# A change to a kernel

A Trainium2 kernel in Tile for eight cores. Each change is traced through the code before it is run; then its result is given, and at the end why.

## The inputs

From the reference program:

~~~python
D_MODEL = 1024
BATCH = 1
SEQ = 256
DEPTH = 2
HEAD_DIM = 64
MIX_WIDTH = 768
MEM_HEADS = 4
MEM_WIDTH = MEM_HEADS * HEAD_DIM
N_MEM = 256
A_Q_HEADS = MIX_WIDTH // HEAD_DIM
A_KV_HEADS = 4
A_GROUP = A_Q_HEADS // A_KV_HEADS
WINDOW = 128
BLOCK = 128
B_HEADS = MIX_WIDTH // (2 * HEAD_DIM)
B_VDIM = 2 * HEAD_DIM
Q_BLOCK = 128
D_FF = 3584
N_EXPERTS = 8
TOP_K = 2
MOE_BLOCK = 128
EPS = 1e-6
NEG_INF = -1e30
N_EVEN = (DEPTH + 1) // 2
N_ODD = DEPTH // 2
A_QW = A_Q_HEADS * HEAD_DIM
A_KVW = A_KV_HEADS * HEAD_DIM
A_IN = A_QW + 2 * A_KVW + MEM_WIDTH
B_IN = 3 * MIX_WIDTH + MEM_WIDTH
OUT_IN = MIX_WIDTH + MEM_WIDTH
kernel_name = 'hybrid_swa_diffattn_memory_moe_encoder'
_drawn_inputs = setup_float32
def setup_float32(seed: int = 0) -> dict:
    key = jax.random.key(0)
    ks = jax.random.split(key, 20)
    f32 = jnp.float32
    def w(k, shape, fan_in):
        return jax.random.normal(k, shape, f32) * fan_in ** -0.5
    x = jax.random.normal(ks[0], (BATCH, SEQ, D_MODEL), f32)
    mem = jax.random.normal(ks[1], (BATCH, N_MEM, D_MODEL), f32)
    norm_g = 1.0 + 0.05 * jax.random.normal(ks[2], (DEPTH, 4, D_MODEL), f32)
    mem_norm_g = 1.0 + 0.05 * jax.random.normal(ks[3], (D_MODEL,), f32)
    w_mem_kv = w(ks[4], (D_MODEL, 2 * MEM_WIDTH), D_MODEL)
    a_w_in = w(ks[5], (N_EVEN, D_MODEL, A_IN), D_MODEL)
    a_sink = 0.5 * jax.random.normal(ks[6], (N_EVEN, A_Q_HEADS), f32)
    a_w_out = w(ks[7], (N_EVEN, OUT_IN, D_MODEL), OUT_IN)
    b_w_in = w(ks[8], (N_ODD, D_MODEL, B_IN), D_MODEL)
    b_lambda = 0.1 * jax.random.normal(ks[9], (N_ODD, 4, HEAD_DIM), f32)
    b_subln_g = 1.0 + 0.05 * jax.random.normal(ks[10], (N_ODD, B_VDIM), f32)
    b_w_out = w(ks[11], (N_ODD, OUT_IN, D_MODEL), OUT_IN)
    ffn_w_gate = w(ks[12], (N_EVEN, D_MODEL, D_FF), D_MODEL)
    ffn_w_up = w(ks[13], (N_EVEN, D_MODEL, D_FF), D_MODEL)
    ffn_w_down = w(ks[14], (N_EVEN, D_FF, D_MODEL), D_FF)
    moe_w_router = w(ks[15], (N_ODD, D_MODEL, N_EXPERTS), D_MODEL)
    moe_w_gate = w(ks[16], (N_ODD, N_EXPERTS, D_MODEL, D_FF), D_MODEL)
    moe_w_up = w(ks[17], (N_ODD, N_EXPERTS, D_MODEL, D_FF), D_MODEL)
    moe_w_down = w(ks[18], (N_ODD, N_EXPERTS, D_FF, D_MODEL), D_FF)
    return {'x': x, 'mem': mem, 'norm_g': norm_g, 'mem_norm_g': mem_norm_g, 'w_mem_kv': w_mem_kv,
            'a_w_in': a_w_in, 'a_sink': a_sink, 'a_w_out': a_w_out,
            'b_w_in': b_w_in, 'b_lambda': b_lambda, 'b_subln_g': b_subln_g, 'b_w_out': b_w_out,
            'ffn_w_gate': ffn_w_gate, 'ffn_w_up': ffn_w_up, 'ffn_w_down': ffn_w_down,
            'moe_w_router': moe_w_router, 'moe_w_gate': moe_w_gate, 'moe_w_up': moe_w_up, 'moe_w_down': moe_w_down}
def setup_float32(seed=0):
    import zlib
    import numpy as np
    out = dict(_drawn_inputs(seed))
    spreads = {}
    factors = {}
    for name, (base, spread) in spreads.items():
        noise = np.random.default_rng([zlib.crc32(name.encode()), seed]).standard_normal(out[name].shape)
        drawn = base * np.exp(spread * noise) if base else spread * noise
        out[name] = jnp.asarray(drawn.astype(out[name].dtype))
    for name, factor in factors.items():
        out[name] = (out[name] * factor).astype(out[name].dtype)
    return out
def setup_inputs():
    return {k: jnp.asarray(v).astype(jnp.bfloat16) for k, v in setup_float32(0).items()}
~~~

## The kernel

This version passes the check below. Parts that the changes do not touch are left out, as marked.

~~~python
import math
import numpy as np
from concourse import bass, mybir
from concourse import dve_ops
from concourse.masks import make_identity
F32 = mybir.dt.float32
BF = mybir.dt.bfloat16
HF = mybir.dt.float16
ACT = mybir.ActivationFunctionType
ALU = mybir.AluOpType
AX = mybir.AxisListType
ds = bass.ds
G8 = [list(range(8))]
EPS = 1e-6
CORE = ("core_a", "core_b", "hbm")
def input_shard_spec():
    return {
        "ffn_w_gate": (None, None, CORE),
        "ffn_w_up": (None, None, CORE),
        "ffn_w_down": (None, CORE, None),
        "b_w_out": (None, CORE, None),
        "moe_w_gate": (None, None, None, CORE),
        "moe_w_up": (None, None, None, CORE),
        "moe_w_down": (None, None, CORE, None),
    }
# ... lines 26 to 38 left out
    ct = np.zeros((8, 128, 8), np.float32)
# ... lines 40 to 46 left out
def kernel(tc, ins, outs):
    nc = tc.nc
    out = outs[0]
    V, S, P, T, SY = nc.vector, nc.scalar, nc.gpsimd, nc.tensor, nc.sync
# ... lines 51 to 56 left out
    ET = mybir.EngineType
    with ExitStack() as es:
        cst = es.enter_context(tc.sbuf_pool(name="cst", bufs=1))
        sb = es.enter_context(tc.sbuf_pool(name="sb", bufs=1))
        wp = es.enter_context(tc.sbuf_pool(name="wp", bufs=NBUF))
        psp = es.enter_context(tc.psum_pool(name="psp", bufs=1))
        es.enter_context(tc.manual_schedule(engines={ET.PE, ET.SP, ET.Activation, ET.DVE, ET.Pool}))
        def ps(tag, shape, dt=F32):
            return psp.tile(shape, dt, name=f"ps_{tag}", tag=f"bank{tag}")
        def t(shape, dt, name, tag=None, pool=None, bufs=None):
            kw = {}
            if tag:
                kw["tag"] = tag
            if bufs:
                kw["bufs"] = bufs
            return (pool or sb).tile(shape, dt, name=name, **kw)
        def dep(inst, on):
            tc.add_manual_dep(inst.ins, on.ins.name, mybir.DependencyInfo(mybir.DependencyClass.Sync, mybir.DependencyReason.DATA), reason="pace")
        x_v = ins["x"][0].rearrange("(b p) d -> p b d", p=128)
        m_v = ins["mem"][0].rearrange("(b p) d -> p b d", p=128)
        xt = t([128, 2, 1024], BF, "xt", "A")
        mt = t([128, 2, 1024], BF, "mt", "B")
        gst = t([80, 128], BF, "gst", pool=cst)
        SY.dma_start(out=xt[:, 0, :], in_=x_v[:, 0, :])
        S.dma_start(out=gst[0:64, :], in_=ins["norm_g"][:, :, :].rearrange("l n (c p) -> (l n c) p", p=128))
        SY.dma_start(out=xt[:, 1, :], in_=x_v[:, 1, :])
        S.dma_start(out=gst[64:72, :], in_=ins["mem_norm_g"][:].rearrange("(c p) -> c p", p=128))
        S.dma_start(out=gst[72:73, :], in_=ins["b_subln_g"][:, :])
        S.preload_act_table_set("natural_log_exp_and_others")
        pid = nc.partition_id()
        grp = pid // 2
        blk = pid % 2
        aw = ins["a_w_in"][0].rearrange("(c p) f -> p c f", p=128)
        wa = t([128, 8, 384], BF, "wa", "W6")
        wv = t([128, 8, 64], BF, "wv")
        SY.dma_start(out=wa[:, :, 0:192], in_=aw[:, :, ds(grp * 192, 192)])
        SY.dma_start(out=wa[:, :, 256:320], in_=aw[:, :, ds(grp * 64 + 768, 64)])
        SY.dma_start(out=wa[:, :, 192:256], in_=aw[:, :, ds(grp * 64 + 1280, 64)])
        ct = t([128, 8], F32, "ct", pool=cst)
        SY.dma_start(out=ct[:], in_=ct_d[ds(pid, 1), :, :].rearrange("o p f -> (o p) f"))
        d0 = t([128, 256], BF, "d0", pool=cst)
        SY.dma_start(out=d0[:], in_=dist0_d[ds(blk, 1), :, :].rearrange("o p f -> (o p) f"))
        sinkb = t([128, 3], BF, "sinkb", pool=cst)
        SY.dma_start(out=sinkb[:], in_=ins["a_sink"][:, ds(grp * 3, 3)].partition_broadcast(128).rearrange("p o f -> p (o f)"))
        SY.dma_start(out=mt[:, 0, :], in_=m_v[:, 0, :])
        SY.dma_start(out=mt[:, 1, :], in_=m_v[:, 1, :])
        SY.dma_start(out=wv[:], in_=aw[:, :, ds(grp * 64 + 1024, 64)])
        mw = ins["w_mem_kv"].rearrange("(c p) f -> p c f", p=128)
        wmk = t([128, 8, 64], BF, "wmk")
        wmv = t([128, 8, 64], BF, "wmv")
        SY.dma_start(out=wmk[:], in_=mw[:, :, ds(grp * 64, 64)])
        SY.dma_start(out=wmv[:], in_=mw[:, :, ds(grp * 64 + 256, 64)])
        wo = t([128, 2, 1024], BF, "wo", "G")
        SY.dma_start(out=wo[:, 0, :], in_=ins["a_w_out"][0, ds(grp * 192, 128), :])
        SY.dma_start(out=wo[0:64, 1, :], in_=ins["a_w_out"][0, ds(grp * 192 + 128, 64), :])
        SY.dma_start(out=wo[64:128, 1, :], in_=ins["a_w_out"][0, ds(grp * 64 + 768, 64), :])
        d1 = t([128, 2, 256], BF, "d1", pool=cst)
        SY.dma_start(out=d1[:], in_=dist1_d[:, :, :])
        lamb = t([128, 4, 64], BF, "lamb", pool=cst)
        SY.dma_start(out=lamb[:], in_=ins["b_lambda"][0].partition_broadcast(128))
        stream = []
        pads = []
        def zero_pads():
            while pads:
                P.memset(pads.pop()[64:128, 3, :], 0.0)
        def piece(dst, src):
            stream.append((dst, src))
        def feed(n, after=None):
            for _ in range(n):
                if not stream:
                    return
                d, s_ = stream.pop(0)
                i = SY.dma_start(out=d, in_=s_)
                if after is not None:
                    dep(i, after)
                    after = None
        def gu_view(w):
            return w.rearrange("(c p) f -> p c f", p=128)
        def queue_expert(g, u, d, fill=False):
            wt = wp.tile([128, 8, 896], BF, name="wgu", tag="gu")
            wd = wp.tile([128, 4, 1024], BF, name="wdn", tag="wd")
            if fill:
                piece(wd[64:128, 3, :], d[384:448, :])
            else:
                pads.append(wd)
            for o, w in ((0, g), (448, u)):
                for hf in range(2):
                    piece(wt[:, 4 * hf:4 * hf + 4, o:o + 448], gu_view(w)[:, 4 * hf:4 * hf + 4, :])
            piece(wd[0:64, 3, :], d[384:448, :])
            piece(wd[:, 0:2, :], d[0:256, :].rearrange("(k p) d -> p k d", p=128))
            piece(wd[:, 2, :], d[256:384, :])
            return wt, wd
        fw, fwd = queue_expert(ins["ffn_w_gate"][0], ins["ffn_w_up"][0], ins["ffn_w_down"][0])
        feed(7)
        bw = ins["b_w_in"][0].rearrange("(c p) f -> p c f", p=128)
        ismem = pid // 6
        midx = (pid - 6) * ismem
        wm1 = t([128, 8, 256], BF, "wm1", "H0")
        mcol = nc.snap(midx * 128, min_val=0, max_val=128)
        piece(wm1[:, :, 0:128], mw[:, :, ds(mcol, 128)])
        piece(wm1[:, :, 128:256], mw[:, :, ds(mcol + 256, 128)])
        wb = t([128, 8, 384], BF, "wb", "W6")
        hidx = nc.snap(pid * (1 - ismem) * 128, min_val=0, max_val=640)
        piece(wb[:, :, 0:128], bw[:, :, ds(nc.snap(pid * 128 + ismem * 1536, min_val=0, max_val=2432), 128)])
        piece(wb[:, :, 128:256], bw[:, :, ds(hidx + 768, 128)])
        piece(wb[:, :, 256:384], bw[:, :, ds(hidx + 1536, 128)])
        wbo = t([128, 1024], BF, "wbo")
        piece(wbo[:], ins["b_w_out"][0])
        wr = t([128, 8, 8], BF, "wr", pool=cst)
        piece(wr[:], ins["moe_w_router"][0].rearrange("(c p) e -> p c e", p=128))
        gw, uw, dw = ins["moe_w_gate"][0], ins["moe_w_up"][0], ins["moe_w_down"][0]
        experts = [queue_expert(gw[e], uw[e], dw[e]) for e in range(NPRE - 1)]
        ident = t([128, 128], BF, "ident", pool=cst)
        make_identity(nc, ident[:])
        onesf = t([128, 128], F32, "onesf", pool=cst)
        P.memset(onesf[:], 1.0)
        epst = t([128, 1], F32, "epst", pool=cst)
        P.memset(epst[:], EPS)
        identh = t([128, 128], HF, "identh", pool=cst)
        P.tensor_copy(identh[:], ident[:])
        wz = t([128, 512], BF, "wz", pool=cst)
        V.memset(wz[:], 0.0)
        onesb = t([128, 128], BF, "onesb", pool=cst)
        V.memset(onesb[:], 1.0 / 1024)
        ones128 = t([128, 128], BF, "ones128", pool=cst)
        V.memset(ones128[:], 1.0 / 128)
        def warm(n, bank, cols=512):
            if n <= 0:
                return
            w = ps(bank, [128, 512])
            for i in range(n):
                T.matmul(w[:, 0:cols], onesb[:], wz[:, 0:cols], start=True, stop=True)
        warm(W0, 7)
        gps = ps(0, [128, 80], BF)
        T.transpose(gps[:, 0:73], gst[0:73, :], ident[0:73, 0:73])
        gT = t([128, 80], F32, "gT", pool=cst)
        V.tensor_copy(gT[:, 0:73], gps[:, 0:73])
        def gcols(l, n):
            return gT[:, (l * 4 + n) * 8:(l * 4 + n) * 8 + 8]
        scr = t([128, 1024], BF, "scr", "H2")
        ss = t([128, 4], F32, "ss", pool=cst)
        rs = t([128, 4], F32, "rs", pool=cst)
        xgT = t([128, 8, 256], HF, "xgT", "C")
        mgT = t([128, 8, 256], HF, "mgT", "D")
        xres = t([128, 8, 2, 16], F32, "xres")
        def stats(src, i, col):
            S.activation(scr[:], src[:, i, :], ACT.Square, accum_out=ss[:, col:col + 1])
        def trans(src, i, dst, gc, bank, res):
            tp = ps(bank, [128, 8, 128], BF)
            for c in range(8):
                T.transpose(tp[:, c, :], src[:, i, c * 128:(c + 1) * 128], ident[:])
            if gc is None:
                V.tensor_copy(dst[:, :, i * 128:(i + 1) * 128], tp[:])
            else:
                V.tensor_tensor(dst[:, :, i * 128:(i + 1) * 128], tp[:], gc.unsqueeze(2).to_broadcast([128, 8, 128]), ALU.mult)
            if res:
                V.tensor_copy(xres[:, :, i, :], tp[:, :, ds(pid * 16, 16)])
        def rstd(dst, src, scale, n=128):
            S.activation(dst, src, ACT.Ln, bias=epst[0:n, 0:1], scale=scale)
            S.activation(dst, dst, ACT.Exp, scale=-0.5)
        rB = t([128, 2, 256], F32, "rB")
        dg = t([128, 2, 128], F32, "dg", "dgx")
        def rbcast(s_, bank):
            rps = ps(bank, [128, 256])
            for i in range(2):
                V.tensor_scalar(dg[:, i, :], ident[:], rs[:, 2 * s_ + i:2 * s_ + i + 1], None, ALU.mult)
                T.matmul(rps[:, i * 128:(i + 1) * 128], onesf[:], dg[:, i, :], start=True, stop=True)
            V.tensor_copy(rB[:, s_, :], rps[:])
        stats(xt, 0, 0)
        stats(xt, 1, 1)
        trans(xt, 0, xgT, gcols(0, 0), 2, True)
        trans(xt, 1, xgT, gcols(0, 0), 3, True)
        rstd(rs[:, 0:2], ss[:, 0:2], 1.0 / 1024)
        warm(W1, 7)
        qps = ps(6, [128, 2, 128])
        def qproj(j):
            for c in range(8):
                T.matmul(qps[:, j, :], wa[:, c, j * 128:(j + 1) * 128], xgT[:, c, ds(blk * 128, 128)], start=(c == 0), stop=(c == 7))
        qproj(0)
        rbcast(0, 1)
        stats(mt, 0, 2)
        stats(mt, 1, 3)
        V.tensor_copy(wa[:, :, 320:384], wa[:, :, 256:320])
        bias0 = t([128, 4, 256], F32, "bias0", "F")
        P.memset(bias0[:, 3, :], 0.0)
        nsink = t([128, 4], F32, "nsink", pool=cst)
        P.memset(nsink[:], 1.0e30)
        P.tensor_scalar(nsink[:, 0:3], sinkb[:], -1.0, None, ALU.mult)
        for h in range(3):
            P.tensor_scalar(bias0[:, h, :], d0[:], ct[:, h:h + 1], None, ALU.mult)
        st = t([128, 4, 257], F32, "st", "E")
        P.tensor_copy(st[:, :, 256], nsink[:])
        wmks = t([128, 8, 64], HF, "wmks", "km")
        wmvs = t([128, 8, 64], HF, "wmvs")
        gmem = gT[:, 64:72]
        P.tensor_tensor(wmks[:], wmk[:], gmem.unsqueeze(2).to_broadcast([128, 8, 64]), ALU.mult)
        P.tensor_tensor(wmvs[:], wmv[:], gmem.unsqueeze(2).to_broadcast([128, 8, 64]), ALU.mult)
        zero_pads()
        kps = ps(7, [128, 256])
        for c in range(8):
            T.matmul(kps[:], wa[:, c, 256:384], xgT[:, c, :], start=(c == 0), stop=(c == 7))
        qproj(1)
        kT = t([128, 256], HF, "kT", "kk")
        V.tensor_tensor(kT[:], kps[:], rB[:, 0, :], ALU.mult)
        qT = t([128, 2, 128], HF, "qT", "qq")
        rq = rB[:, 0, ds(blk * 128, 128)]
        V.scalar_tensor_tensor(qT[:], qps[:], 0.125, rq.unsqueeze(1).to_broadcast([128, 2, 128]), ALU.mult, ALU.mult)
        trans(mt, 0, mgT, None, 2, False)
        spA = ps(4, [128, 2, 256])
        spB = ps(5, [128, 2, 256])
        T.matmul(spA[:, 0, :], qT[0:64, 0, :], kT[0:64, :], start=True, stop=True)
        T.matmul(spB[:, 0, :], qT[64:128, 0, :], kT[64:128, :], start=True, stop=True)
        T.matmul(spA[:, 1, :], qT[0:64, 1, :], kT[0:64, :], start=True, stop=True)
        heads = [spA[:, 0, :], spB[:, 0, :], spA[:, 1, :], spB[:, 1, :]]
        nmx = t([128, 4], F32, "nmx")
        sm = t([128, 4], F32, "sm")
        rd = t([128, 4], F32, "rd")
        pe = t([128, 4, 258], HF, "pe", "H3")
        dgr = t([128, 4, 128], HF, "dgr", "dgx")
        pT = t([128, 4, 2, 128], HF, "pT", "P2")
        def scores(n, bias, st_, st2, pe_, nm_, sm_, src, init):
            V.custom_op(dve_ops.TENSOR_TENSOR_REDUCE_ADD_MIN, out=st_, in0=src, in1=bias, s0=init, s1=-1.0, accum_out=nm_)
            S.activation(pe_, st2, ACT.Exp, scale=-1.0, bias=nm_, accum_out=sm_)
        def score0(h):
            scores(h, bias0[:, h, :], st[:, h, 0:256], st[:, h, :], pe[:, h, 0:257], nmx[:, h:h + 1], sm[:, h:h + 1], heads[h], nsink[:, h:h + 1])
        rstd(rs[:, 2:4], ss[:, 2:4], 1.0 / 1024)
        score0(0)
        trans(mt, 1, mgT, None, 3, False)
        rbcast(1, 1)
        score0(1)
        score0(2)
        mkps = ps(7, [128, 256])
        for c in range(8):
            T.matmul(mkps[64:128, :], wmks[:, c, :], mgT[:, c, :], start=(c == 0), stop=(c == 7))
        mkT = t([128, 256], HF, "mkT", "mm")
        V.tensor_tensor(mkT[64:128, :], mkps[64:128, :], rB[64:128, 1, :], ALU.mult)
        T.matmul(spB[:, 1, :], qT[64:128, 1, :], mkT[64:128, :], start=True, stop=True)
        score0(3)
        vps = ps(6, [128, 2, 64])
        for i in range(2):
            for c in range(8):
                T.matmul(vps[:, i, :], xgT[:, c, i * 128:(i + 1) * 128], wv[:, c, :], start=(c == 0), stop=(c == 7))
        vt = t([128, 2, 64], HF, "vt")
        for i in range(2):
            S.activation(vt[:, i, :], vps[:, i, :], ACT.Copy, scale=rs[:, i:i + 1])
        def norm_t(hp):
            V.reciprocal(rd[:, 2 * hp:2 * hp + 2], sm[:, 2 * hp:2 * hp + 2])
            for h in (2 * hp, 2 * hp + 1):
                V.tensor_scalar(dgr[:, h, :], identh[:], rd[:, h:h + 1], None, ALU.mult)
            ptp = ps(2 + hp, [128, 2, 2, 128])
            for hh in range(2):
                for kb in range(2):
                    T.matmul(ptp[:, hh, kb, :], pe[:, hp * 2 + hh, kb * 128:(kb + 1) * 128], dgr[:, hp * 2 + hh, :], start=True, stop=True)
            return ptp
        ptp = norm_t(0)
        S.copy(pT[:, 0:2], ptp[:])
        mvps = ps(6, [128, 2, 64])
        for i in range(2):
            for c in range(8):
                T.matmul(mvps[:, i, :], mgT[:, c, i * 128:(i + 1) * 128], wmvs[:, c, :], start=(c == 0), stop=(c == 7))
        mvt = t([128, 2, 64], HF, "mvt")
        for i in range(2):
            S.activation(mvt[:, i, :], mvps[:, i, :], ACT.Copy, scale=rs[:, 2 + i:3 + i])
        ptp = norm_t(1)
        S.copy(pT[:, 2], ptp[:, 0])
        V.tensor_copy(pT[:, 3], ptp[:, 1])
        ops0 = ps(4, [128, 2, 128])
        for h in range(4):
            lo = (h % 2) * 64
            for kb in range(2):
                lhs = vt[:, kb, :] if h < 3 else mvt[:, kb, :]
                T.matmul(ops0[lo:lo + 64, h // 2, :], lhs, pT[:, h, kb, :], start=(kb == 0), stop=(kb == 1))
        mixT = t([128, 2, 128], HF, "mixT", "mx")
        V.tensor_copy(mixT[:], ops0[:])
        osend = t([128, 8, 8, 16], HF, "osend", "K1")
        for half in range(2):
            op = ps(6 + half, [128, 4, 128])
            for cc in range(4):
                c = half * 4 + cc
                for k in range(2):
                    T.matmul(op[:, cc, :], wo[:, k, c * 128:(c + 1) * 128], mixT[:, k, :], start=(k == 0), stop=(k == 1))
            dst = osend[:, :, half * 4:half * 4 + 4, :].rearrange("p s c t -> p c s t")
            src = op[:].rearrange("p c (s t) -> p c s t", s=8)
            fl = (V.tensor_copy if half == 0 else S.copy)(dst, src)
        orecv = t([128, 8, 8, 16], HF, "orecv", "H1")
        def exchange(pairs, **pat):
            with tc.collective(replica_groups=G8, shared_outs=[d for d, _ in pairs], sems=len(pairs)) as cc:
                ns = [cc.remote_dma_broadcast_einops(d, s_, remote_sem=cc.sems[i], **pat) for i, (d, s_) in enumerate(pairs)]
                for i, (d, _) in enumerate(pairs):
                    cc.wait_inc(cc.sems[i], ns[i], acquire=[d])
        def a2a(dst, src):
            exchange([(dst[:, :, 4 * h:4 * h + 4, :].rearrange("p r c n -> p r (c n)"), src[:, :, 4 * h:4 * h + 4, :].rearrange("p r c n -> p r (c n)"))
                      for h in range(2)], rearrange="R p S f -> S p R f")
        def allgather(dst, src):
            exchange([(dst[:, :, 4 * h:4 * h + 4, :].rearrange("p r c n -> p r (c n)"), src[:, 4 * h:4 * h + 4].rearrange("p c b t -> p (c b t)"))
                      for h in range(2)], repeat="R p f -> S p R f")
        a2a(orecv, osend)
        feed(NF1)
        feed(NF2, fl)
        warm(4, 7)
        lscr = t([128, 2, 64], F32, "lscr", pool=cst)
        lsum = t([128, 2], F32, "lsum", pool=cst)
        for i in range(2):
            V.tensor_tensor(lscr[:, i, :], lamb[:, 2 * i, :], lamb[:, 2 * i + 1, :], ALU.mult)
            V.reduce_sum(lsum[:, i:i + 1], lscr[:, i, :], axis=AX.X)
        S.activation(lsum[:], lsum[:], ACT.Exp)
        lam_init = 0.8 - 0.6 * math.exp(-0.3)
        nlam = t([128, 1], F32, "nlam", pool=cst)
        V.tensor_tensor(nlam[:], lsum[:, 1:2], lsum[:, 0:1], ALU.subtract)
        V.tensor_scalar(nlam[:], nlam[:], lam_init, ct[:, 4:5], ALU.subtract, ALU.mult)
        hf = t([128, 1], F32, "hf", pool=cst)
        V.tensor_scalar(hf[:], ct[:, 4:5], -0.5, None, ALU.mult)
        gsub = t([128, 1], F32, "gsub", pool=cst)
        V.tensor_scalar(gsub[:], gT[:, 72:73], 1.0 - lam_init, ct[:, 4:5], ALU.mult, ALU.mult)
        V.tensor_tensor(gsub[:], gsub[:], ct[:, 5:6], ALU.add)
        def rms_stat(src_cbt, nm):
            sq = t([128, 8, 2, 16], BF, f"sq{nm}", "sq", bufs=2)
            S.activation(sq[:], src_cbt, ACT.Square)
            warm(WS, 7)
            mp = ps(1, [128, 32])
            for c in range(8):
                T.matmul(mp[:], onesb[:], sq[:, c, :, :].rearrange("p b t -> p (b t)"), start=(c == 0), stop=(c == 7))
            r = t([128, 32], F32, f"r{nm}", "rr", bufs=2)
            rstd(r[:], mp[:], 1.0)
            return r[:].rearrange("p (b t) -> p b t", b=2).unsqueeze(1).to_broadcast([128, 8, 2, 16])
        def gbc(l, n):
            return gcols(l, n).unsqueeze(2).unsqueeze(3).to_broadcast([128, 8, 2, 16])
        def post_norm(o_cbt, l, n, xin, nm, dt=F32):
            u = t([128, 8, 2, 16], F32, f"u{nm}", "u", bufs=2)
            V.tensor_tensor(u[:], o_cbt, gbc(l, n), ALU.mult)
            r = rms_stat(o_cbt, nm)
            warm(WP, 7)
            V.tensor_tensor(u[:], u[:], r, ALU.mult)
            xo = t([128, 8, 2, 16], dt, f"x{nm}", "xo" if dt == F32 else "h4b", bufs=3 if dt == F32 else 1)
            V.tensor_tensor(xo[:], u[:], xin[:], ALU.add)
            return xo
        def pre_norm(xin, l, n, nm, dt=HF):
            r = rms_stat(xin[:], nm)
            warm(WQ, 7)
            u = t([128, 8, 2, 16], F32, f"u{nm}", "u", bufs=2)
            V.tensor_tensor(u[:], xin[:], gbc(l, n), ALU.mult)
            h = t([128, 8, 2, 16], dt, f"h{nm}", "h", bufs=2)
            return h, V.tensor_tensor(h[:], u[:], r, ALU.mult), u, r
        o1 = ps(0, [128, 8, 2, 16])
        for h in range(2):
            for g in range(4):
                last = T.matmul(o1[:, 4 * h:4 * h + 4].rearrange("p c b t -> p b c t"), identh[:],
                                orecv[:, 2 * g:2 * g + 2, 4 * h:4 * h + 4, :], start=(g == 0), stop=(g == 3))
        x1 = post_norm(o1[:], 0, 1, xres, "1")
        h1, hi, _, _ = pre_norm(x1, 0, 2, "2")
        S.preload_act_table_set("silu_and_others")
        wm1s = t([128, 8, 256], HF, "wm1s", "H3")
        V.tensor_tensor(wm1s[:], wm1[:], gmem.unsqueeze(2).to_broadcast([128, 8, 256]), ALU.mult)
        hT = t([128, 8, 8, 32], HF, "hT", "C")
        allgather(hT, h1)
        feed(NF3, hi)
        warm(WX, 7)
        def sw_mul(hid, sg, pa, k):
            pass
        hid = t([128, 4, 256], HF, "hid", "K1")
        V.memset(hid[64:128, 3, :], 0.0)
        sg = t([128, 4, 256], F32, "sg", "A")
        big = t([128, 8, 8, 32], HF, "fsend", "B")
        fb = [ps(2 + i, [128, 2, 256]) for i in range(4)]
        def blkp(j):
            return fb[j // 2][:, j % 2, :]
        first = None
        for h in range(2):
            for j in (3, 0, 4, 6):
                for c in range(4 * h, 4 * h + 4):
                    mm = T.matmul(blkp(j), fw[:, c, j * 128:(j + 1) * 128], hT[:, :, c, :], start=(c == 0), stop=(c == 7))
                if first is None:
                    first = mm
        for j in (3, 0, 4, 1, 5, 2):
            if j in (1, 5, 2):
                for c in range(8):
                    T.matmul(blkp(j), fw[:, c, j * 128:(j + 1) * 128], hT[:, :, c, :], start=(c == 0), stop=(c == 7))
            if j < 4:
                n = 64 if j == 3 else 128
                S.activation(sg[0:n, j, :], blkp(j)[0:n], ACT.Silu)
                if j == 3:
                    V.tensor_tensor(hid[0:64, 3, :], blkp(6)[64:128], sg[0:64, 3, :], ALU.mult)
                if j == 2:
                    V.tensor_tensor(hid[0:64, 2, :], blkp(5)[64:128], sg[0:64, 2, :], ALU.mult)
                    V.tensor_tensor(hid[64:128, 2, :], blkp(6)[0:64], sg[64:128, 2, :], ALU.mult)
            else:
                k = j - 4
                V.tensor_tensor(hid[0:64, k, :], blkp(3 + k)[64:128], sg[0:64, k, :], ALU.mult)
                V.tensor_tensor(hid[64:128, k, :], blkp(4 + k)[0:64], sg[64:128, k, :], ALU.mult)
        S.preload_act_table_set("natural_log_exp_and_others")
        def down_out(get_lhs, rhs_of_k, ks, send, banks):
            pts = [ps(b, [128, 2, 256]) for b in banks]
            def mms(cp, kl):
                for ci in range(2):
                    for k in kl:
                        T.matmul(pts[cp][:, ci, :], get_lhs(k, cp * 2 + ci), rhs_of_k(k), start=(ci == 0 and k == ks[0]), stop=(ci == 1 and k == ks[-1]))
# ... lines 453 to 455 left out
            for cp in range(4):
                mms(cp, ks[-1:] if cp < 2 else ks)
                dst = send[:, :, cp * 2:cp * 2 + 2, :].rearrange("p s c n -> p c s n")
                src = pts[cp][:].rearrange("p c (s n) -> p c s n", s=8)
                last = (V.tensor_copy if cp % 2 == 0 else S.copy)(dst, src)
            return last
        fl = down_out(lambda k, c: fwd[:, k, c * 128:(c + 1) * 128], lambda k: hid[:, k, :], [3, 0, 1, 2], big, (6, 0, 2, 3))
        frecv = t([128, 8, 8, 32], HF, "frecv", "F")
        a2a(frecv, big)
        experts.append(queue_expert(gw[NPRE - 1], uw[NPRE - 1], dw[NPRE - 1]))
        zero_pads()
        feed(NF4, fl)
        km = t([128, 256], F32, "km", "km")
        vm = t([128, 2, 2, 128], F32, "vm", "H2")
        P.memset(vm[:], 0.0)
        kmp = ps(4, [128, 256])
        for c in range(8):
            T.matmul(kmp[:], wm1s[:, c, 0:128], mgT[:, c, :], start=(c == 0), stop=(c == 7))
        V.scalar_tensor_tensor(km[:], kmp[:], ct[:, 5:6], rB[:, 1, :], ALU.mult, ALU.mult)
        vmp = ps(5, [128, 2, 128])
        for i in range(2):
            for c in range(8):
                T.matmul(vmp[:, i, :], mgT[:, c, i * 128:(i + 1) * 128], wm1s[:, c, 128:256], start=(c == 0), stop=(c == 7))
        for i in range(2):
            for a in range(2):
                V.tensor_scalar(vm[:, a, i, a * 64:a * 64 + 64], vmp[:, i, a * 64:a * 64 + 64], rs[:, 2 + i:3 + i], ct[:, 5:6], ALU.mult, ALU.mult)
        bias1 = t([128, 2, 256], F32, "bias1", pool=cst)
        P.tensor_scalar(bias1[:], d1[:], ct[:, 3:4], None, ALU.mult)
        warm(WX, 7)
        def sum8(recv, tag):
            o = ps(tag, [128, 8, 2, 16])
            for h in range(2):
                for r in range(8):
                    last = T.matmul(o[:, 4 * h:4 * h + 4].rearrange("p c b t -> p (c b t)"), identh[:],
                                    recv[:, r, 4 * h:4 * h + 4, :].rearrange("p c n -> p (c n)"), start=(r == 0), stop=(r == 7))
            return o, last
        f1, last = sum8(frecv, 0)
        x2 = post_norm(f1[:], 0, 3, x1, "3")
# ... lines 494 to 496 left out
        feed(NF5, hi)
        warm(WX, 7)
        q1p = ps(4, [128, 256])
        k1p = ps(5, [128, 256])
        v1t = ps(6, [128, 256])
        for h in range(2):
            for i, o in enumerate((q1p, k1p, v1t)):
                for c in range(4 * h, 4 * h + 4):
                    mm = T.matmul(o[:], wb[:, c, i * 128:(i + 1) * 128], hT1[:, :, c, :], start=(c == 0), stop=(c == 7))
        q1 = t([128, 256], HF, "q1", "qq")
        S.activation(q1[:], q1p[:], ACT.Copy, scale=0.125)
        k1 = t([128, 256], HF, "k1", "kk")
        V.scalar_tensor_tensor(k1[:], k1p[:], ct[:, 4:5], km[:], ALU.mult, ALU.add)
        s1 = [ps(2 + a, [128, 2, 256]) for a in range(2)]
        for qb in range(2):
# ... lines 512 to 533 left out
        def norm1(qb):
            for a in range(2):
                i = qb * 2 + a
                V.reciprocal(rd1[:, i:i + 1], sm1[:, i:i + 1])
                V.tensor_scalar(dgr1[:, i, :], identh[:], rd1[:, i:i + 1], None, ALU.mult)
                for kb in range(2):
                    T.matmul(tps[qb][:, a, kb, :], pe1[:, qb, a, kb * 128:(kb + 1) * 128], dgr1[:, qb * 2 + a, :], start=True, stop=True)
# ... lines 541 to 574 left out
        P.affine_select(out=tri[:, 0, :], in_=tri[:, 0, :], compare_op=ALU.is_gt, fill=0.0, base=0, pattern=[[1, 128]], channel_multiplier=-1)
# ... lines 576 to 608 left out
        tp = ps(3, [32, 8, 128], HF)
# ... lines 610 to 624 left out
        hall = t([128, 2, 1032], HF, "hall", "F")
        def gather_rows(dst, src):
            exchange([(dst[:, b, :], src[b * 16:(b + 1) * 16, :]) for b in range(2)], repeat="R t f -> S (R t) f")
        gather_rows(hall, row)
# ... lines 629 to 633 left out
        def zero_gt():
            gt_ = [ps(i, [128, 4, 128]) for i in range(4)]
            for g in gt_:
                T.matmul(g[:].rearrange("p a b -> p (a b)"), onesb[:], wz[:], start=True, stop=True)
            return gt_
        gt0 = zero_gt()
        M = t([128, 2, 8], F32, "M")
# ... lines 641 to 644 left out
        mm = T.matmul(rk[:, 0, :], tri[:, 0, :], Mb[:, 0, :], start=True, stop=True)
# ... lines 646 to 660 left out
        def overflow():
            over.append(nc.values_load(mxi[0:1, 0:1], min_val=0, max_val=256))
        def moe_pass(off, first):
# ... lines 664 to 668 left out
            def onehots(e):
                for b in range(2):
                    (V if e < 2 else P).tensor_scalar(pm[:, b, e, :], io[:, off:off + 128], rks[:, b, e:e + 1], M[:, b, e:e + 1], ALU.is_equal, ALU.mult)
            def gather(e):
                for hf in range(2):
                    pt = gt[(e % 2) * 2 + hf]
                    for ci in range(4):
                        for b in range(2):
                            c = hf * 4 + ci
                            T.matmul(pt[:, ci, :].shape_from_register(srs[e]), hall[:, b, c * 128:(c + 1) * 128],
                                     pm[:, b, e, :].shape_from_register(srs[e]), start=(b == 0), stop=(b == 1))
                    (V.tensor_copy if hf == 0 else S.copy)(xes[e // 2][:, e % 2, hf * 4:hf * 4 + 4, :], pt[:])
            def ctrans(e):
                pc = ps(7 if e % 2 else 4, [128, 257])
                for b in range(2):
                    T.matmul(pc[:, b * 128:(b + 1) * 128], pm[:, b, e, :], ident[:], start=(b == 0), stop=False)
                for b in range(2):
                    T.matmul(pc[:, 256:257], pm[:, b, e, :], hall[:, b, 1024 + e:1025 + e], start=False, stop=(b == 1))
                V.tensor_copy(gs[:, e:e + 1], pc[:, 256:257])
                S.copy(cT[:, e].rearrange("p b t -> p (b t)"), pc[:, 0:256])
# ... lines 689 to 704 left out
            def down(e, wd):
                ys = t([128, 2, 512], HF, "ys", "ys", bufs=2)
                for hf in range(2):
                    yd = ps(7 if hf else 4, [128, 512])
                    for k in range(4):
                        T.matmul(yd[:], hids[e][:, k, :], wd[:, k, hf * 512:(hf + 1) * 512], start=(k == 0), stop=(k == 3))
                    if hf == 0:
                        V.tensor_scalar(ys[:, hf, :], yd[:], gs[:, e:e + 1], None, ALU.mult)
                    else:
                        S.activation(ys[:, hf, :], yd[:], ACT.Copy, scale=gs[:, e:e + 1])
                yss[e] = ys
            def comb(e):
                if e == 0:
                    for i in range(4):
                        yp[i] = ps(i, [128, 2, 8, 32])
                for c in range(8):
                    T.matmul(yp[c // 2][:, c % 2], yss[e][:, c // 4, (c % 4) * 128:(c % 4 + 1) * 128], cT[:, e].rearrange("p b t -> p (b t)"),
                             start=(e == 0 and c % 2 == 0), stop=(e == 7 and c % 2 == 1))
            W = dict(enumerate(experts)) if first else {}
            def need(e):
                if e < 8 and e not in W:
                    W[e] = queue_expert(gw[e], uw[e], dw[e], True)
                    feed(200)
            def ahead(e):
                if first and e + NPRE < 8:
                    W[e + NPRE] = queue_expert(gw[e + NPRE], uw[e + NPRE], dw[e + NPRE], True)
                    feed(200)
# ... lines 732 to 773 left out
            for i in range(4):
                for b in range(2):
                    dst = ysend[:, :, 2 * i:2 * i + 2, b * 16:(b + 1) * 16].rearrange("p s c t -> p c s t")
                    src = yp[i][:].rearrange("p c x y -> p c (x y)")[:, :, b * 128:(b + 1) * 128].rearrange("p c (s t) -> p c s t", s=8)
                    if first:
                        (V.tensor_copy if i % 2 == 0 else S.copy)(dst, src)
                    else:
                        V.tensor_tensor(dst, src, dst, ALU.add)
        moe_pass(0, True)
        if FALLBACK:
            with tc.If(over[0] > 128):
                moe_pass(128, False)
                warm(ALIGN, 4)
        S.preload_act_table_set("natural_log_exp_and_others")
        yrecv = t([128, 8, 8, 32], HF, "yrecv", "D")
        a2a(yrecv, ysend)
        m1, _ = sum8(yrecv, 0)
        xb = post_norm(m1[:], 1, 3, x3, "7", BF)
        tp = ps(2, [32, 8, 128], BF)
        for c in range(8):
            T.transpose(tp[:, c, :], xb[:, c, :, :].rearrange("p b t -> p (b t)"), ident[:])
        orow = t([32, 1024], BF, "orow", "K1")
        V.tensor_copy(orow[:, 0:512], tp[:, 0:4].rearrange("p c d -> p (c d)"))
        S.copy(orow[:, 512:1024], tp[:, 4:8].rearrange("p c d -> p (c d)"))
        ga = t([128, 2, 1024], BF, "ga", "G")
        gather_rows(ga, orow)
        for b in range(2):
            SY.dma_start(out=out[0, b * 128:(b + 1) * 128, :], in_=ga[:, b, :])
NBUF, NPRE = 5, 5
W0, W1, WX, WS, WP, WQ, WH = 0, 0, 8, 2, 7, 4, 4
NF1, NF2, NF3, NF4, NF5, NF6 = 1, 6, 9, 7, 10, 9
FALLBACK = True
ALIGN = 40
~~~

## The check

Each version is built for the chip and then run in the instruction-level simulator with its race detector on. The run must end, and the outputs must be finite and agree with the reference within bounds. A version can fail by a data race, a semaphore race, a deadlock, NaN or inf, wrong values, a read of memory that it has not written, or a refusal by the build. The simulator fills memory that was never written with NaN and refuses most reads of bytes that still belong to an earlier tile. Tile gives a tile its slot at its first write; tiles of one tag take their slots in the order in which the code first writes them, while other ready work may be reordered; a deadlock over slots is found when the kernel is built.

## Change 1, to the kernel above

~~~diff
--- before.py
+++ after.py
@@ -87,25 +87,28 @@
         grp = pid // 2
         blk = pid % 2
         aw = ins["a_w_in"][0].rearrange("(c p) f -> p c f", p=128)
-        wa = t([128, 8, 384], BF, "wa", "W6")
+        wa = t([128, 8, 448], BF, "wa", "W6")
         wv = t([128, 8, 64], BF, "wv")
-        SY.dma_start(out=wa[:, :, 0:192], in_=aw[:, :, ds(grp * 192, 192)])
+        SY.dma_start(out=wa[:, :, 0:256], in_=aw[:, :, ds(grp * 192, 256)])
         SY.dma_start(out=wa[:, :, 256:320], in_=aw[:, :, ds(grp * 64 + 768, 64)])
-        SY.dma_start(out=wa[:, :, 192:256], in_=aw[:, :, ds(grp * 64 + 1280, 64)])
+        SY.dma_start(out=wa[:, :, 384:448], in_=aw[:, :, ds(grp * 64 + 1280, 64)])
+        SY.dma_start(out=mt[:, 0, :], in_=m_v[:, 0, :])
+        SY.dma_start(out=mt[:, 1, :], in_=m_v[:, 1, :])
         ct = t([128, 8], F32, "ct", pool=cst)
         SY.dma_start(out=ct[:], in_=ct_d[ds(pid, 1), :, :].rearrange("o p f -> (o p) f"))
         d0 = t([128, 256], BF, "d0", pool=cst)
         SY.dma_start(out=d0[:], in_=dist0_d[ds(blk, 1), :, :].rearrange("o p f -> (o p) f"))
         sinkb = t([128, 3], BF, "sinkb", pool=cst)
         SY.dma_start(out=sinkb[:], in_=ins["a_sink"][:, ds(grp * 3, 3)].partition_broadcast(128).rearrange("p o f -> p (o f)"))
-        SY.dma_start(out=mt[:, 0, :], in_=m_v[:, 0, :])
-        SY.dma_start(out=mt[:, 1, :], in_=m_v[:, 1, :])
-        SY.dma_start(out=wv[:], in_=aw[:, :, ds(grp * 64 + 1024, 64)])
         mw = ins["w_mem_kv"].rearrange("(c p) f -> p c f", p=128)
         wmk = t([128, 8, 64], BF, "wmk")
         wmv = t([128, 8, 64], BF, "wmv")
         SY.dma_start(out=wmk[:], in_=mw[:, :, ds(grp * 64, 64)])
+        SY.dma_start(out=wv[:], in_=aw[:, :, ds(grp * 64 + 1024, 64)])
         SY.dma_start(out=wmv[:], in_=mw[:, :, ds(grp * 64 + 256, 64)])
+        xown = t([32, 1024], BF, "xown")
+        for b in range(2):
+            SY.dma_start(out=xown[b * 16:(b + 1) * 16, :], in_=ins["x"][0, ds(b * 128 + pid * 16, 16), :])
         wo = t([128, 2, 1024], BF, "wo", "G")
         SY.dma_start(out=wo[:, 0, :], in_=ins["a_w_out"][0, ds(grp * 192, 128), :])
         SY.dma_start(out=wo[0:64, 1, :], in_=ins["a_w_out"][0, ds(grp * 192 + 128, 64), :])
@@ -168,8 +171,6 @@
         experts = [queue_expert(gw[e], uw[e], dw[e]) for e in range(NPRE - 1)]
         ident = t([128, 128], BF, "ident", pool=cst)
         make_identity(nc, ident[:])
-        onesf = t([128, 128], F32, "onesf", pool=cst)
-        P.memset(onesf[:], 1.0)
         epst = t([128, 1], F32, "epst", pool=cst)
         P.memset(epst[:], EPS)
         identh = t([128, 128], HF, "identh", pool=cst)
@@ -186,11 +187,12 @@
             w = ps(bank, [128, 512])
             for i in range(n):
                 T.matmul(w[:, 0:cols], onesb[:], wz[:, 0:cols], start=True, stop=True)
+        gps = ps(0, [128, 80], BF)
         warm(W0, 7)
-        gps = ps(0, [128, 80], BF)
         T.transpose(gps[:, 0:73], gst[0:73, :], ident[0:73, 0:73])
         gT = t([128, 80], F32, "gT", pool=cst)
         V.tensor_copy(gT[:, 0:73], gps[:, 0:73])
+        warm(W1, 7)
         def gcols(l, n):
             return gT[:, (l * 4 + n) * 8:(l * 4 + n) * 8 + 8]
         scr = t([128, 1024], BF, "scr", "H2")
@@ -199,44 +201,50 @@
         xgT = t([128, 8, 256], HF, "xgT", "C")
         mgT = t([128, 8, 256], HF, "mgT", "D")
         xres = t([128, 8, 2, 16], F32, "xres")
-        def stats(src, i, col):
-            S.activation(scr[:], src[:, i, :], ACT.Square, accum_out=ss[:, col:col + 1])
-        def trans(src, i, dst, gc, bank, res):
-            tp = ps(bank, [128, 8, 128], BF)
-            for c in range(8):
-                T.transpose(tp[:, c, :], src[:, i, c * 128:(c + 1) * 128], ident[:])
-            if gc is None:
-                V.tensor_copy(dst[:, :, i * 128:(i + 1) * 128], tp[:])
-            else:
-                V.tensor_tensor(dst[:, :, i * 128:(i + 1) * 128], tp[:], gc.unsqueeze(2).to_broadcast([128, 8, 128]), ALU.mult)
-            if res:
-                V.tensor_copy(xres[:, :, i, :], tp[:, :, ds(pid * 16, 16)])
         def rstd(dst, src, scale, n=128):
             S.activation(dst, src, ACT.Ln, bias=epst[0:n, 0:1], scale=scale)
             S.activation(dst, dst, ACT.Exp, scale=-0.5)
-        rB = t([128, 2, 256], F32, "rB")
-        dg = t([128, 2, 128], F32, "dg", "dgx")
-        def rbcast(s_, bank):
-            rps = ps(bank, [128, 256])
-            for i in range(2):
-                V.tensor_scalar(dg[:, i, :], ident[:], rs[:, 2 * s_ + i:2 * s_ + i + 1], None, ALU.mult)
-                T.matmul(rps[:, i * 128:(i + 1) * 128], onesf[:], dg[:, i, :], start=True, stop=True)
-            V.tensor_copy(rB[:, s_, :], rps[:])
+        dg = t([128, 4, 128], HF, "dg", "dgx")
+        def stats(src, i, col):
+            S.activation(scr[:], src[:, i, :], ACT.Square, accum_out=ss[:, col:col + 1])
+            rstd(rs[:, col:col + 1], ss[:, col:col + 1], 1.0 / 1024)
+        def diag(col):
+            V.tensor_scalar(dg[:, col, :], identh[:], rs[:, col:col + 1], None, ALU.mult)
+        def trans(src, i, col, banks):
+            tps_ = [ps(b, [128, 4, 128]) for b in banks]
+            for c in range(8):
+                T.matmul(tps_[c // 4][:, c % 4, :], src[:, i, c * 128:(c + 1) * 128], dg[:, col, :], start=(c % 4 == 0), stop=(c % 4 == 3))
+            return tps_
+        def evac(tp, dst, i, h, gc, eng):
+            if eng is V:
+                V.tensor_tensor(dst[:, 4 * h:4 * h + 4, i * 128:(i + 1) * 128], tp[:], gc[:, 4 * h:4 * h + 4].unsqueeze(2).to_broadcast([128, 4, 128]), ALU.mult)
+            else:
+                for c in range(4):
+                    S.activation(dst[:, 4 * h + c, i * 128:(i + 1) * 128], tp[:, c, :], ACT.Copy, scale=gc[:, 4 * h + c:4 * h + c + 1])
+        gmem = gT[:, 64:72]
+        P.tensor_copy(wa[:, :, 320:384], wa[:, :, 256:320])
+        P.tensor_copy(wa[:, :, 192:256], wa[:, :, 384:448])
         stats(xt, 0, 0)
         stats(xt, 1, 1)
-        trans(xt, 0, xgT, gcols(0, 0), 2, True)
-        trans(xt, 1, xgT, gcols(0, 0), 3, True)
-        rstd(rs[:, 0:2], ss[:, 0:2], 1.0 / 1024)
-        warm(W1, 7)
-        qps = ps(6, [128, 2, 128])
-        def qproj(j):
-            for c in range(8):
-                T.matmul(qps[:, j, :], wa[:, c, j * 128:(j + 1) * 128], xgT[:, c, ds(blk * 128, 128)], start=(c == 0), stop=(c == 7))
-        qproj(0)
-        rbcast(0, 1)
+        diag(0)
+        tx = trans(xt, 0, 0, (2, 3))
+        evac(tx[0], xgT, 0, 0, gcols(0, 0), V)
+        diag(1)
+        evac(tx[1], xgT, 0, 1, gcols(0, 0), V)
+        tx = trans(xt, 1, 1, (0, 1))
+        evac(tx[0], xgT, 1, 0, gcols(0, 0), V)
+        evac(tx[1], xgT, 1, 1, gcols(0, 0), S)
         stats(mt, 0, 2)
         stats(mt, 1, 3)
-        V.tensor_copy(wa[:, :, 320:384], wa[:, :, 256:320])
+        warm(W2, 7)
+        qps = ps(6, [128, 2, 128])
+        kps = ps(7, [128, 256])
+        for c in range(8):
+            T.matmul(qps[:, 0, :], wa[:, c, 0:128], xgT[:, c, ds(blk * 128, 128)], start=(c == 0), stop=False)
+        for c in range(8):
+            T.matmul(kps[:], wa[:, c, 256:384], xgT[:, c, :], start=(c == 0), stop=(c == 7))
+        for c in range(8):
+            T.matmul(qps[:, 1, :], wa[:, c, 128:256], xgT[:, c, ds(blk * 128, 128)], start=False, stop=(c == 7))
         bias0 = t([128, 4, 256], F32, "bias0", "F")
         P.memset(bias0[:, 3, :], 0.0)
         nsink = t([128, 4], F32, "nsink", pool=cst)
@@ -246,22 +254,11 @@
             P.tensor_scalar(bias0[:, h, :], d0[:], ct[:, h:h + 1], None, ALU.mult)
         st = t([128, 4, 257], F32, "st", "E")
         P.tensor_copy(st[:, :, 256], nsink[:])
-        wmks = t([128, 8, 64], HF, "wmks", "km")
-        wmvs = t([128, 8, 64], HF, "wmvs")
-        gmem = gT[:, 64:72]
-        P.tensor_tensor(wmks[:], wmk[:], gmem.unsqueeze(2).to_broadcast([128, 8, 64]), ALU.mult)
-        P.tensor_tensor(wmvs[:], wmv[:], gmem.unsqueeze(2).to_broadcast([128, 8, 64]), ALU.mult)
         zero_pads()
-        kps = ps(7, [128, 256])
-        for c in range(8):
-            T.matmul(kps[:], wa[:, c, 256:384], xgT[:, c, :], start=(c == 0), stop=(c == 7))
-        qproj(1)
         kT = t([128, 256], HF, "kT", "kk")
-        V.tensor_tensor(kT[:], kps[:], rB[:, 0, :], ALU.mult)
+        V.tensor_copy(kT[:], kps[:])
         qT = t([128, 2, 128], HF, "qT", "qq")
-        rq = rB[:, 0, ds(blk * 128, 128)]
-        V.scalar_tensor_tensor(qT[:], qps[:], 0.125, rq.unsqueeze(1).to_broadcast([128, 2, 128]), ALU.mult, ALU.mult)
-        trans(mt, 0, mgT, None, 2, False)
+        S.activation(qT[:], qps[:], ACT.Copy, scale=0.125)
         spA = ps(4, [128, 2, 256])
         spB = ps(5, [128, 2, 256])
         T.matmul(spA[:, 0, :], qT[0:64, 0, :], kT[0:64, :], start=True, stop=True)
@@ -279,26 +276,30 @@
             S.activation(pe_, st2, ACT.Exp, scale=-1.0, bias=nm_, accum_out=sm_)
         def score0(h):
             scores(h, bias0[:, h, :], st[:, h, 0:256], st[:, h, :], pe[:, h, 0:257], nmx[:, h:h + 1], sm[:, h:h + 1], heads[h], nsink[:, h:h + 1])
-        rstd(rs[:, 2:4], ss[:, 2:4], 1.0 / 1024)
+        diag(2)
+        tm0 = trans(mt, 0, 2, (2, 3))
         score0(0)
-        trans(mt, 1, mgT, None, 3, False)
-        rbcast(1, 1)
+        diag(3)
+        tm1 = trans(mt, 1, 3, (0, 1))
         score0(1)
         score0(2)
-        mkps = ps(7, [128, 256])
-        for c in range(8):
-            T.matmul(mkps[64:128, :], wmks[:, c, :], mgT[:, c, :], start=(c == 0), stop=(c == 7))
-        mkT = t([128, 256], HF, "mkT", "mm")
-        V.tensor_tensor(mkT[64:128, :], mkps[64:128, :], rB[64:128, 1, :], ALU.mult)
-        T.matmul(spB[:, 1, :], qT[64:128, 1, :], mkT[64:128, :], start=True, stop=True)
-        score0(3)
+        evac(tm0[0], mgT, 0, 0, gmem, V)
+        evac(tm0[1], mgT, 0, 1, gmem, V)
+        evac(tm1[0], mgT, 1, 0, gmem, V)
+        evac(tm1[1], mgT, 1, 1, gmem, S)
         vps = ps(6, [128, 2, 64])
         for i in range(2):
             for c in range(8):
                 T.matmul(vps[:, i, :], xgT[:, c, i * 128:(i + 1) * 128], wv[:, c, :], start=(c == 0), stop=(c == 7))
         vt = t([128, 2, 64], HF, "vt")
-        for i in range(2):
-            S.activation(vt[:, i, :], vps[:, i, :], ACT.Copy, scale=rs[:, i:i + 1])
+        mkps = ps(7, [128, 256])
+        for c in range(8):
+            T.matmul(mkps[64:128, :], wmk[:, c, :], mgT[:, c, :], start=(c == 0), stop=(c == 7))
+        mkT = t([128, 256], HF, "mkT", "mm")
+        V.tensor_copy(mkT[64:128, :], mkps[64:128, :])
+        T.matmul(spB[:, 1, :], qT[64:128, 1, :], mkT[64:128, :], start=True, stop=True)
+        score0(3)
+        S.copy(vt[:], vps[:])
         def norm_t(hp):
             V.reciprocal(rd[:, 2 * hp:2 * hp + 2], sm[:, 2 * hp:2 * hp + 2])
             for h in (2 * hp, 2 * hp + 1):
@@ -313,10 +314,9 @@
         mvps = ps(6, [128, 2, 64])
         for i in range(2):
             for c in range(8):
-                T.matmul(mvps[:, i, :], mgT[:, c, i * 128:(i + 1) * 128], wmvs[:, c, :], start=(c == 0), stop=(c == 7))
+                T.matmul(mvps[:, i, :], mgT[:, c, i * 128:(i + 1) * 128], wmv[:, c, :], start=(c == 0), stop=(c == 7))
         mvt = t([128, 2, 64], HF, "mvt")
-        for i in range(2):
-            S.activation(mvt[:, i, :], mvps[:, i, :], ACT.Copy, scale=rs[:, 2 + i:3 + i])
+        S.copy(mvt[:], mvps[:])
         ptp = norm_t(1)
         S.copy(pT[:, 2], ptp[:, 0])
         V.tensor_copy(pT[:, 3], ptp[:, 1])
@@ -351,6 +351,10 @@
             exchange([(dst[:, :, 4 * h:4 * h + 4, :].rearrange("p r c n -> p r (c n)"), src[:, 4 * h:4 * h + 4].rearrange("p c b t -> p (c b t)"))
                       for h in range(2)], repeat="R p f -> S p R f")
         a2a(orecv, osend)
+        xtp = ps(5, [128, 8, 32], BF)
+        for c in range(8):
+            T.transpose(xtp[:, c, :], xown[:, c * 128:(c + 1) * 128], ident[0:32, 0:32])
+        V.tensor_copy(xres[:].rearrange("p c b t -> p c (b t)"), xtp[:])
         feed(NF1)
         feed(NF2, fl)
         warm(4, 7)
@@ -405,12 +409,22 @@
         x1 = post_norm(o1[:], 0, 1, xres, "1")
         h1, hi, _, _ = pre_norm(x1, 0, 2, "2")
         S.preload_act_table_set("silu_and_others")
-        wm1s = t([128, 8, 256], HF, "wm1s", "H3")
-        V.tensor_tensor(wm1s[:], wm1[:], gmem.unsqueeze(2).to_broadcast([128, 8, 256]), ALU.mult)
         hT = t([128, 8, 8, 32], HF, "hT", "C")
         allgather(hT, h1)
         feed(NF3, hi)
-        warm(WX, 7)
+        km = t([128, 256], F32, "km", "km")
+        vm = t([128, 2, 2, 128], F32, "vm", "H2")
+        P.memset(vm[:], 0.0)
+        kmp = ps(6, [128, 256])
+        for c in range(8):
+            T.matmul(kmp[:], wm1[:, c, 0:128], mgT[:, c, :], start=(c == 0), stop=(c == 7))
+        V.tensor_scalar(km[:], kmp[:], ct[:, 5:6], None, ALU.mult)
+        vmp = ps(7, [128, 2, 128])
+        for i in range(2):
+            for c in range(8):
+                T.matmul(vmp[:, i, :], mgT[:, c, i * 128:(i + 1) * 128], wm1[:, c, 128:256], start=(c == 0), stop=(c == 7))
+        for a in range(2):
+            V.tensor_scalar(vm[:, a, :, a * 64:a * 64 + 64], vmp[:, :, a * 64:a * 64 + 64], ct[:, 5:6], None, ALU.mult)
         def sw_mul(hid, sg, pa, k):
             pass
         hid = t([128, 4, 256], HF, "hid", "K1")
@@ -465,20 +479,6 @@
         experts.append(queue_expert(gw[NPRE - 1], uw[NPRE - 1], dw[NPRE - 1]))
         zero_pads()
         feed(NF4, fl)
-        km = t([128, 256], F32, "km", "km")
-        vm = t([128, 2, 2, 128], F32, "vm", "H2")
-        P.memset(vm[:], 0.0)
-        kmp = ps(4, [128, 256])
-        for c in range(8):
-            T.matmul(kmp[:], wm1s[:, c, 0:128], mgT[:, c, :], start=(c == 0), stop=(c == 7))
-        V.scalar_tensor_tensor(km[:], kmp[:], ct[:, 5:6], rB[:, 1, :], ALU.mult, ALU.mult)
-        vmp = ps(5, [128, 2, 128])
-        for i in range(2):
-            for c in range(8):
-                T.matmul(vmp[:, i, :], mgT[:, c, i * 128:(i + 1) * 128], wm1s[:, c, 128:256], start=(c == 0), stop=(c == 7))
-        for i in range(2):
-            for a in range(2):
-                V.tensor_scalar(vm[:, a, i, a * 64:a * 64 + 64], vmp[:, i, a * 64:a * 64 + 64], rs[:, 2 + i:3 + i], ct[:, 5:6], ALU.mult, ALU.mult)
         bias1 = t([128, 2, 256], F32, "bias1", pool=cst)
         P.tensor_scalar(bias1[:], d1[:], ct[:, 3:4], None, ALU.mult)
         warm(WX, 7)
@@ -803,4 +803,5 @@
 W0, W1, WX, WS, WP, WQ, WH = 0, 0, 8, 2, 7, 4, 4
 NF1, NF2, NF3, NF4, NF5, NF6 = 1, 6, 9, 7, 10, 9
 FALLBACK = True
+W2 = 0
 ALIGN = 40
~~~

### Trace

1. Hunks in order.
- Loads: `wa` grows to 448 columns (tag W6), query load 0:256, memory query to 384:448; `mt` moved earlier, `wv` later; new `xown` [32,1024] from `x`.
- `onesf` removed; `gps` (bank 0) and `warm` calls moved.
- `trans` becomes a matmul against `dg` (HF, tag dgx), two fp32 banks per call; `evac` added; `rB`, `rbcast` removed; `rstd` moves into `stats`; two Pool copies in `wa`; `qps` (bank 6) and `kps` (bank 7) regrouped.
- `wmks`, `wmvs` removed; `kT`, `qT` are plain evacuations.
- Memory transposes use banks 2,3 and 0,1; `vps`, `mkps`, `vt` reordered.
- `xres` now comes from `xtp` (bank 5).
- `wm1s` removed; `km`, `vm` move before the FFN, banks 6 and 7. `W2 = 0` added.

2. `wa`. For grp=0 the load reads columns 0:256; for grp=1, 192:448; for grp=3, 576:832, inside A_IN = 1536. Columns 192:256 first hold a stranger's head. Does the query use it? `P.tensor_copy(wa[:, :, 192:256], wa[:, :, 384:448])` stands before the `qps` matmuls in the code and overlaps their operand `wa[:, c, 128:256]`, so tracked dependencies put DMA, Pool copy and matmul in that order. Source 384:448 is written by its own DMA (grp=3: 1472:1536, the exact end). The other copy fills 320:384 from 256:320, and `kps` reads 256:384. The two Pool copies share no bytes, so the Q7 cores' independence, as the Trainium skill gives it in its GPSIMD Engine Reference, makes no hazard between them.

3. Space. W6 grows from 6144 to 7168 bytes and `xown` adds 2048: +3072. Removed: `onesf` 512, `rB` 2048, `wmvs` 1024: -3584. The dgx slot was 1024 bytes and stays 1024; km still needs 1024. The printed sum falls.

4. Statistics. `stats(xt, 0, 0)` writes `ss[:, 0:1]`, then `rs[:, 0:1]`; columns 1, 2 and 3 likewise. `diag(col)` reads the same column. Every `dg[:, col]` is written before its `trans`: diag(0), diag(1), diag(2), diag(3). `epst` and `identh` are written above.

5. New `trans`. Output element is sum over k of src[k,d]*dg[k,j] = src[j,d]*rs[j], the transposed, normalised row. Stationary BF and moving HF are both 2-byte types, the mix that `wa` with `xgT` also has. A tile [128,4,128] fp32 is 2048 bytes, one bank. Do the flags lose a column block? c=0 has start and clears the bank's bits over all quadrants; c=1,2,3 write disjoint columns whose bits are clear, so each overwrites. c=4 starts the second bank, c=7 ends it. The Trainium skill, PSUM — Partial Sum Buffer, names this idiom as sound.

6. `evac` covers h=0 (c 0:4) and h=1 (c 4:8). The vector form takes one PSUM and one SBUF input. The scalar form loops c=0..3, reading `gc[:, 4 * h + c:...]`, a [128,1] fp32 scale, and writing [128,128] blocks. For i=0,1 and h=0,1 all eight quarters of `xgT`, and later of `mgT`, are written; the sets differ only by gain, `gcols(0, 0)` against `gmem`. Every byte is filled before a matmul reads.

7. `qps`. c=0 of the first half starts bank 6 and clears it. Then `kps` runs in bank 7, which cannot disturb bank 6. The second half has `start=False` for c=0: bits clear, overwrite; c=1..7 add. The scalar read of all of `qps` follows c=7's stop. Result finite and right.

8. Scaling. Previously K was multiplied by `rB` and Q by 0.125 and rB. Now `xgT` carries rs, so `tensor_copy` for kT and scale 0.125 for qT match. `vt` loses `rs` for the same reason. `mgT` carries rs and gmem, so raw `wmk`, `wmv` and `wm1` replace the gained ones: once each, neither doubled nor lost. rs in HF costs about 2^-11 relative, on the scale of the HF storage already used.

9. Bank order and the fixed engine queues. Could the evacuations close a cycle? PE: trans(xt,0) in 2,3; trans(xt,1) in 0,1; projections; scores 0..2; tm0 in 2,3; tm1 in 0,1; vps; mkps; memory score. V: diag(0), evac, diag(1), evac, evac, kT, diag(2), score0(0), diag(3), score0(1), score0(2), three evacs, mkT, score0(3). tm0 needs banks 2,3, freed by V before kT. tm1[1] needs bank 1, freed by ACT's evac of tx[1], ahead of stats(mt) on ACT. ACT's Exp for score 2 waits on V only, and its evac of tm1[1] waits on PE trans(mt,1), already behind diag(3). mkps waits on both engines' evacs, neither waiting on mkps. Every wait points backwards in the code.

10. Later reuse. `ptp` in banks 2 and 3 follows tm0's evacs. `vps` in bank 6 waits for `qT`'s read; `mvps` waits for `S.copy(vt[:], vps[:])`. `dgr` takes dgx after tm1's reads of `dg`. Before `mkps`, bank 7's `kps` was read by `kT`.

11. `xown`. b=0 loads rows pid*16..+16, b=1 rows 128+pid*16; pid=7 ends at 256. Transposing [32,128] with `ident[0:32, 0:32]` gives [128,32], column b*16+t, the order of `xres` [c,b,t]. Every count is even and aligned, so the paired 2-byte PSUM writes land properly. Bank 5's `spB` was last read by score0(3). `xres` is written before `post_norm` reads it.

12. Moved `kmp`/`vmp`. Is `wm1` there? The first queue has 7 pieces, fed at once; `feed(1)` and `feed(6)` then issue both wm1 pieces, three wb, wbo and wr. This precedes the new matmuls. The wb pieces wait for `wa` readers, all earlier. Bank 6 previously held `op` (V reads), bank 7 `op` and warm tiles. `fb` uses 2..5, and `down_out` asks for bank 6 after km's read. One correction to the idea that only PE matters here: V's vm write also waits for `P.memset(vm[:], 0.0)` behind the collective. The send of `h1` is traced earlier and does not need vm, so this delays but cannot cycle. vm takes H2 after `scr`, last written in stats(mt,1,3).

13. `vm[:, a, :, a*64:a*64+64]` is [128,2,64], as is `vmp[:, :, a*64:...]`: for a=0 columns 0:64, for a=1 64:128, both i at once. The memset zeros the rest. mgT in slot D is live until after these reads, since its reads only moved earlier.

14. Left-out lines (tables, parts of down_out, lines 494-660, moe_pass) might name `onesf`, `rB` or `wm1s`; that cannot be settled here, and no printed remaining line does.

15. Forecast. No printed step gives a fault. The riskiest new access is the query's read of `wa[:, c, 128:256]` over bytes written twice; `P.tensor_copy(wa[:, :, 192:256], wa[:, :, 384:448])`, placed ahead of the matmuls, closes it. Next is `qps[:, 1, :]` with no start, closed by the start at c=0 of the first half in the same bank. The version should pass.

Verdict before the run: it passes the check (chance of passing: 88 in 100).

### Result

The version passed the check.

## Why change 1 passed

A near version read memory that it had not written, or went out of bounds:

~~~text
concourse.bass_interp.WorkerFailure: Worker process crashed during simulation: 1 (exit code 1), 2 (exit code 1), 3 (exit code 1), 4 (exit code 1), 5 (exit code 1), 6 (exit code 1), 7 (exit code 1), 8 (exit code 1)
Worker 1 raised RuntimeError: Attempt to read data for sbuf tensor wa_124 (id: 9) accessed memory that's partially uninitialized
(The other workers' errors are in this exception's `raised`, and on stderr.)
~~~

From that version to this one:

~~~diff
--- before.py
+++ after.py
@@ -223,4 +223,6 @@
                     S.activation(dst[:, 4 * h + c, i * 128:(i + 1) * 128], tp[:, c, :], ACT.Copy, scale=gc[:, 4 * h + c:4 * h + c + 1])
         gmem = gT[:, 64:72]
+        P.tensor_copy(wa[:, :, 320:384], wa[:, :, 256:320])
+        P.tensor_copy(wa[:, :, 192:256], wa[:, :, 384:448])
         stats(xt, 0, 0)
         stats(xt, 1, 1)
@@ -244,6 +246,4 @@
         for c in range(8):
             T.matmul(qps[:, 1, :], wa[:, c, 128:256], xgT[:, c, ds(blk * 128, 128)], start=False, stop=(c == 7))
-        P.tensor_copy(wa[:, :, 320:384], wa[:, :, 256:320])
-        P.tensor_copy(wa[:, :, 192:256], wa[:, :, 384:448])
         bias0 = t([128, 4, 256], F32, "bias0", "F")
         P.memset(bias0[:, 3, :], 0.0)
~~~

The place most likely to break is `wa`. No load fills columns 320:384, and columns 192:256 arrive holding columns of `aw` that belong to another group: its first query head for grp 0 to 2, and the first key head (768:832) for grp 3. The two lines `P.tensor_copy(wa[:, :, 320:384], wa[:, :, 256:320])` and `P.tensor_copy(wa[:, :, 192:256], wa[:, :, 384:448])` make both ranges right. They are traced before the matmuls on `wa[:, c, 256:384]` and `wa[:, c, 128:256]`, so Tile records write before read and makes the matmuls wait.

The near version differs only in that these copies stand after the three projection loops. Its message says a read of `wa_124` met memory that is "partially uninitialized". The message names no instruction. The printed code leaves one reader, the `kps` matmul: 320:384 is the only part of `wa` that no load fills, and no other printed instruction reads it. The `qps` matmul on 128:256 would have found initialized bytes there, but the wrong head in 192:256; no run shows that value error.

The rule comes from the code and the message: a traced read depends only on writes traced before it. The earlier passing kernel had `V.tensor_copy(wa[:, :, 320:384], wa[:, :, 256:320])` ahead of `kps`, and loaded the memory query straight into 192:256.

The trace in hindsight. The forecast was right. Step 2 decided it: it put the copy into 192:256 ahead of its reader. For 320:384 it named the copy and its reader `kps` but did not state their order, which the code has the same way round.

Step 6 is false in "all eight quarters of `xgT`": two `i` times two `h` give four quarters per tile, eight over `xgT` and `mgT` together.

Step 9 is false in "ACT's Exp for score 2 waits on V only": it reads `st[:, h, :]`, whose column 256 comes from `P.tensor_copy(st[:, :, 256], nsink[:])`. That copy is traced earlier, so no cycle follows.

Step 15 ranked the query's overwritten bytes as riskiest; the near run's message fits the key duplicate instead. Step 14 left names in unprinted lines open, and the pass settles it. The pass also settles the bank and slot order doubts of steps 9, 10 and 12 for the simulator.

To carry over. When a change builds part of an operand tile by on-chip copies instead of loads, check for each column range that its copy is traced before the first matmul reading it, since Tile orders a read only after writes already traced.
